# A change to a kernel

A Trainium2 kernel in Tile. Each change is traced through the code before it is run; then its result is given, and at the end why.

## The inputs

From the reference program:

~~~python
D_MODEL = 1024
BATCH = 1
SEQ = 256
DEPTH = 2
MIX_W = D_MODEL // 4
N_BRANCH = 4
CHUNK = 64
EPS = 1e-6
ROPE_BASE = 10000.0
CONV_K = 4
RET_HEADS = 4
RET_DK = MIX_W // RET_HEADS
RET_DV = MIX_W // RET_HEADS
SSD_HEADS = 4
SSD_P = MIX_W // SSD_HEADS
SSD_N = 128
SSD_GROUPS = 2
SSD_CONV_CH = MIX_W + 2 * SSD_GROUPS * SSD_N
GLA_HEADS = 4
GLA_DK = MIX_W // (2 * GLA_HEADS)
GLA_DV = MIX_W // GLA_HEADS
GLA_RANK = 16
GLA_TAU = 16.0
ML_HEADS = 4
ML_DK = MIX_W // ML_HEADS
ML_DV = MIX_W // ML_HEADS
D_FF = 2816
N_EXPERTS = 8
TOP_K = 2
EXPERT_FF = 2816
IN_SIZES = (
    MIX_W, MIX_W, MIX_W, MIX_W,
    MIX_W, SSD_CONV_CH, SSD_HEADS,
    GLA_HEADS * GLA_DK, GLA_HEADS * GLA_DK, MIX_W, MIX_W, GLA_RANK,
    2 * MIX_W, MIX_W, MIX_W, ML_HEADS, ML_HEADS,
    N_BRANCH * D_MODEL,
)
IN_COLS = sum(IN_SIZES)
Q_BLOCK = 128
NEG_INF = -1e30
MLA_HEADS = 8
QK_NOPE = 64
QK_ROPE = 32
V_HEAD = 64
Q_LORA = 256
KV_LORA = 128
ROPE_THETA = 10000.0
POOL_GROUPS = 4
def setup_inputs(seed=0):
    out = dict(first_inputs(seed))
    for name, value in second_inputs(seed + 1).items():
        if name != "x":
            out[name + "_2"] = value
    return out
def setup_inputs(seed=0):
    import zlib
    import numpy as np
    out = dict(_drawn_inputs(seed))
    spreads = {}
    factors = {'ret_norm_g': 4.864,
     'gla_norm_g': 2.789,
     'ml_conv_b': 3.07,
     'ml_b_i': 64.0,
     'ml_norm_g': 8.0,
     'g_cq_2': 5.71,
     'g_ckv_2': 3.471}
    for name, (base, spread) in spreads.items():
        noise = np.random.default_rng([zlib.crc32(name.encode()), seed]).standard_normal(out[name].shape)
        drawn = base * np.exp(spread * noise) if base else spread * noise
        out[name] = jnp.asarray(drawn.astype(out[name].dtype))
    for name, factor in factors.items():
        out[name] = (out[name] * factor).astype(out[name].dtype)
    return out
~~~

## The kernel

This version passes the check below. Parts that the changes do not touch are left out, as marked.

~~~python
from contextlib import ExitStack, contextmanager
import numpy as np
import concourse.bass as bass
import concourse.tile as tile
from concourse import mybir
F32 = mybir.dt.float32
F32R = mybir.dt.float32r
I32 = mybir.dt.int32
AF = mybir.ActivationFunctionType
ALU = mybir.AluOpType
AX = mybir.AxisListType
PSUM = bass.MemoryType.PSUM
D = 1024
S = 256
KD = D // 128
FF = 2816
NE = 8
EPS = 1e-6
NEG = -1e30
KH = 2
K2 = KH // 2
def const_tables():
# ... lines 23 to 33 left out
    ang = (t.astype(np.float32)[None, :] * np.tile(inv.astype(np.float32), 4)[:, None]).astype(np.float32)
# ... lines 35 to 59 left out
CBASE = ["U", "L", "ones", "before", "iota1"]
CONE = ["caus", "mneg", "qcos", "qsin", "kcos", "ksin", "gsub", "gblk", "hmask", "bmask"]
CTWO = ["mcos", "msin", "rcnt"]
def pack(parts):
    off, cols, n = {}, [], 0
    for name, a in parts:
        a = np.asarray(a)
        if a.shape[0] < 128:
            a = np.concatenate([a, np.zeros((128 - a.shape[0], a.shape[1]), a.dtype)], 0)
        off[name] = (n, a.shape[1])
        n += a.shape[1]
        cols.append(a)
    return np.ascontiguousarray(np.concatenate(cols, 1)), off
def fm(v):
    return np.ascontiguousarray(v.reshape(-1, 128).T)
def bc(v):
    return np.broadcast_to(v.reshape(1, -1), (128, v.size))
GAINS = [("mix_norm_g", 0), ("mix_norm_g", 1), ("ffn_norm_g", 0), ("ffn_norm_g", 1), ("final_norm_g", None),
# ... lines 78 to 100 left out
class Net:
    def __init__(self, ctx, tc, A, offs, stop=None):
        self.tc, self.nc, self.A, self.offs, self.stop = tc, tc.nc, A, offs, stop
        nc = tc.nc
        self.const = ctx.enter_context(tc.tile_pool(name="const", bufs=1))
        self.wp = ctx.enter_context(tc.tile_pool(name="wp", bufs=1))
        self.act = ctx.enter_context(tc.tile_pool(name="act", bufs=1))
        self.ps = ctx.enter_context(tc.tile_pool(name="ps", bufs=4, space=PSUM))
        lead = self.const.tile([128, A["lead"].shape[1]], F32, name="lead")
        self.x = [self.const.tile([128, D], F32, name=f"x{t}") for t in range(2)]
        self.xss = self.new_ss()
        self.cb = self.const.tile([128, A["cbase"].shape[1]], F32, name="cbase")
# ... lines 113 to 125 left out
        self.cone = self.const.tile([128, 1], F32, name="cone1")
        nc.vector.memset(self.cone, 1.0)
    def mm(self, name="mm"):
        return self.ps.tile([128, 512], F32, tag="mm", name=name)
    def sm(self, name="sm"):
        return self.ps.tile([128, 512], F32, tag="sm", name=name)
    def wload(self, src, width=512):
        nc = self.nc
        srcs = src if isinstance(src, list) else [src]
        k = srcs[0].shape[0] // 128
        n = sum(a.shape[1] for a in srcs)
        out = []
        with self.prio(WPRIO):
            raw = self.wp.tile([128, RAWCOLS], F32, tag="raw", name="raw", bufs=RAWBUFS)
            rv = raw[:, :k * n].rearrange("p (k c) -> p k c", k=k)
            c = 0
            for a in srcs:
                nc.sync.dma_start(rv[:, :, c:c + a.shape[1]], a.rearrange("(k p) c -> p k c", p=128))
                c += a.shape[1]
            for kk in range(k):
                row = []
                for c in range(0, n, width):
                    m = min(width, n - c)
                    hi = self.wp.tile([128, 512], F32R, tag="whi", name="whi", bufs=SPBUFS)
                    lo = self.wp.tile([128, 512], F32R, tag="wlo", name="wlo", bufs=SPBUFS)
                    self.split(hi[:, :m], lo[:, :m], rv[:, kk, c:c + m])
                    row.append((hi, lo))
                out.append(row)
        return out
    @contextmanager
    def prio(self, p):
        old = self.tc.cur_priority
        self.tc.cur_priority = p
        yield
        self.tc.cur_priority = old
    def mm3(self, out, a, b, start, stop):
        mm = self.nc.tensor.matmul
        mm(out, a[0], b[0], start=start, stop=False)
        mm(out, a[1], b[0], start=False, stop=False)
        mm(out, a[0], b[1], start=False, stop=stop)
    def split(self, hi, lo, src, scale=None):
        nc = self.nc
        if scale is None:
            nc.scalar.copy(hi, src)
            nc.vector.tensor_tensor(lo, src, hi.bitcast(F32), ALU.subtract)
        else:
            nc.scalar.activation(hi, src, AF.Copy, scale=scale)
            nc.vector.scalar_tensor_tensor(lo, src, scale, hi.bitcast(F32), ALU.mult, ALU.subtract)
    def rstd(self, ss, inv_n, pool, tag, mul=1.0):
        nc = self.nc
        n = ss.shape[-1]
        v, y, u, z = [pool.tile([128, n], F32, tag="rs" + tag + a, name="rs" + a, bufs=2) for a in "vyuz"]
# ... lines 178 to 190 left out
    def gain(self, src):
        g = self.T([128, D], "gain")
        with self.prio(CPRIO):
            self.nc.sync.dma_start(g, src.partition_broadcast(128))
        return g
    def sumsq(self, src, ss, junk):
        self.nc.scalar.activation(junk[:, :src.shape[-1]], src, AF.Square, accum_out=ss)
    def sq_half(self, src, ss, c, scale=1.0):
        junk = self.act.tile([128, 512], F32, tag="junk", name="junk", bufs=2)
        self.nc.scalar.activation(junk, src, AF.Square, scale=scale, accum_out=ss[:, c:c + 1])
    def new_ss(self):
        return [self.act.tile([128, 2], F32, tag=f"xss{t}", name="xss", bufs=2) for t in range(2)]
    def rstd_of(self, ss):
        s = self.act.tile([128, 1], F32, tag="nss", name="nss", bufs=2)
        self.tt(s, ss[:, 0:1], ss[:, 1:2], ALU.add)
        return self.rstd(s, 1.0 / D, self.act, "n")
    def norm_begin(self, g):
        self.ng = g
        self.nhT = [self.act.tile([128, KD, S], F32R, tag=f"hT{i}", name=f"hT{i}") for i in range(2)]
    def norm_tile(self, t):
        nc, hT, g = self.nc, self.nhT, self.ng
        ts = slice(t * 128, (t + 1) * 128)
        for q in range(0, KD, 4):
            p = self.sm("pT")
            for k in range(4):
                nc.tensor.transpose(p[:, k * 128:(k + 1) * 128], self.x[t][:, (q + k) * 128:(q + k + 1) * 128],
                                    self.ident)
            for k in range(4):
                self.split(hT[0][:, q + k, ts], hT[1][:, q + k, ts], p[:, k * 128:(k + 1) * 128],
                           g[:, q + k:q + k + 1])
    def norm_scale(self, rs=None, feat=True):
        nc = self.nc
        rr = self.act.tile([128, 4], F32, tag="rr", name="rr", bufs=2)
        if rs is None:
            s = self.act.tile([128, 2], F32, tag="nss2", name="nss2", bufs=2)
# ... lines 226 to 230 left out
        if feat:
            rb = self.act.tile([128, S], F32, tag="rb", name="rb", bufs=2)
            dg = self.act.tile([128, S], F32, tag="dg", name="dg")
# ... lines 234 to 242 left out
    def keep_t(self, out, p, t):
        self.nc.scalar.activation(out, p, AF.Copy, scale=self.r[t])
    def keep_f(self, out, p):
        n = p.shape[-1] // S
        rb = self.rb[:p.shape[0]]
        if n == 1:
            self.tt(out, p, rb, ALU.mult)
        else:
            self.tt(out.rearrange("p (a s) -> p a s", a=n), p.rearrange("p (a s) -> p a s", a=n),
                    rb.unsqueeze(1).to_broadcast([p.shape[0], n, S]), ALU.mult)
    def to_T(self, hT, h, t, n, scale=None):
        nc = self.nc
        for q in range(0, n, 4):
            m = min(4, n - q)
            p = self.sm("pT")
            for k in range(m):
                nc.tensor.transpose(p[:, k * 128:(k + 1) * 128], h[:, (q + k) * 128:(q + k + 1) * 128], self.ident)
            pv = p[:, :m * 128].rearrange("p (k i) -> p k i", k=m)
            self.split(hT[0][:, q:q + m, t * 128:(t + 1) * 128], hT[1][:, q:q + m, t * 128:(t + 1) * 128], pv,
                       scale)
    def tok(self, hT, k, t):
        return (hT[0][:, k, t * 128:(t + 1) * 128], hT[1][:, k, t * 128:(t + 1) * 128])
    def gemm(self, hT, src, parts, by_tile=False):
        nc = self.nc
        nK = src.shape[0] // 128
        outs = []
        for p in parts:
            if p[0] == "t":
                outs.append([self.mm(), self.mm()])
            else:
                outs.append(None)
        nf = sum(p[0] == "f" for p in parts)
        fb = self.fb = [self.mm() for _ in range((nf + 1) // 2)]
        j = 0
        for i, p in enumerate(parts):
            if p[0] == "f":
                outs[i] = fb[j // 2][:, (j % 2) * S:(j % 2 + 1) * S]
                j += 1
        if by_tile:
            ws = [self.wload(src[k0 * 128:(k0 + KH) * 128, :]) for k0 in range(0, nK, KH)]
            for t in range(2):
                for k in range(nK):
                    hi, lo = ws[k // KH][k % KH][0]
                    for p, o in zip(parts, outs):
                        cs = slice(p[1], p[1] + p[2])
                        self.mm3(o[t][:, :p[2]], self.tok(hT, k, t), (hi[:, cs], lo[:, cs]), k == 0, k == nK - 1)
            return outs
        for k0 in range(0, nK, KH):
            nk = min(KH, nK - k0)
            w = self.wload(src[k0 * 128:(k0 + nk) * 128, :])
            self.gemm_half(hT, w, k0, nk, nK, parts, outs)
        return outs
    def gemm_half(self, hT, w, k0, nk, nK, parts, outs):
        for kk in range(nk):
            k = k0 + kk
            hi, lo = w[kk][0]
            st, sp = k == 0, k == nK - 1
            jf = 0
            for p, o in zip(parts, outs):
                if p[0] == "t":
                    c0, n = p[1], p[2]
                    for t in range(2):
                        self.mm3(o[t][:, :n], self.tok(hT, k, t),
                                 (hi[:, c0:c0 + n], lo[:, c0:c0 + n]), st, sp)
                else:
                    self.mmf(o, p[1](hi), p[1](lo), hT, k, st and jf % 2 == 0, sp)
                    jf += 1
    def T(self, shape, tag, dt=F32, bufs=1):
        return self.mx.tile(shape, dt, tag=tag, name=tag, bufs=bufs)
    def slot(self, shape, name):
        return self.view(self.mx.tile([128, 512], F32, tag="slot", name=name, bufs=NSLOT), shape)
    def eslot(self, shape, name):
        return self.view(self.mx.tile([128, 512], F32, tag="eslot", name=name, bufs=NESLOT), shape)
    @staticmethod
    def view(t, shape):
        n = int(np.prod(shape[1:]))
        v = t[:shape[0], :n]
        if len(shape) == 3:
            return v.rearrange("p (a b) -> p a b", a=shape[1])
        if len(shape) == 4:
            return v.rearrange("p (a b c) -> p a b c", a=shape[1], b=shape[2])
        return v
    def P(self, name):
        o, w = self.offs[self.pp_name][name + str(self.layer)]
        return self.pp[:, o:o + w]
    def half(self, name):
        o, w = self.offs[self.pp_name][name + str(self.layer)]
        o -= self.offs[self.pp_name]["ssd_conv_b" + str(self.layer)][0]
        return self.convh[:, o:o + w]
    def tt(self, out, a, b, op):
        self.nc.vector.tensor_tensor(out, a, b, op)
    def silu2(self, out, src):
        self.nc.scalar.activation(out, src, AF.Tanh, scale=0.5)
        self.nc.vector.scalar_tensor_tensor(out, out, 1.0, src, ALU.add, ALU.mult)
    def log_sig_parts(self, z, tag, scale=1.0):
        nc = self.nc
        shp = list(z.shape)
        m0, e, ln = [self.T(shp, tag + n) for n in "mel"]
        nc.vector.tensor_scalar(m0, z, 0.0, scale, ALU.min, ALU.mult)
        nc.scalar.activation(e, z, AF.Abs)
        nc.scalar.activation(e, e, AF.Exp, scale=-1.0)
        nc.scalar.activation(ln, e, AF.Ln, bias=self.cone[:, 0:1])
        return m0, e, ln
    def conv_silu(self, src, w, b, taps, out):
        nc = self.nc
        acc = self.T([128, S], "cva", bufs=2)
        sg = self.T([128, S], "cvs", bufs=2)
        nc.scalar.activation(acc, src, AF.Identity, bias=b, scale=w[:, taps - 1:taps])
        for s in range(1, taps):
            nc.vector.scalar_tensor_tensor(acc[:, s:], src[:, :S - s], w[:, taps - 1 - s:taps - s],
                                           acc[:, s:], ALU.mult, ALU.add)
        nc.scalar.activation(sg, acc, AF.Tanh)
        nc.vector.scalar_tensor_tensor(out, sg, 1.0, acc, ALU.add, ALU.mult)
    def head_out(self, o, gate, g, tag, add=0.0):
        nc = self.nc
        sq = self.slot([128, 8, 64], "hsq")
        ss = self.T([128, 8], "hss", bufs=2)
        y = self.slot([128, 8, 64], "hy")
        o8 = o.rearrange("p (a d) -> p a d", d=64)
        nc.scalar.activation(sq, o8, AF.Square)
        nc.vector.tensor_reduce(ss, sq, AX.X, ALU.add)
        r = self.rstd(ss, 1.0 / 64, self.mx, "h", 0.5)
        self.tt(y, o8, r.unsqueeze(2).to_broadcast([128, 8, 64]), ALU.mult)
        yf = y.rearrange("p a d -> p (a d)")
        nc.vector.scalar_tensor_tensor(yf, gate, add, yf, ALU.add, ALU.mult)
        return self.br_T(y.rearrange("p (t a) d -> p t (a d)", t=2), g, 2, tag)
    def br_T(self, y, g, n, tag):
        nc = self.nc
        hl = [self.T([128, n, S], f"{tag}{i}", F32R) for i in range(2)]
        for q in range(0, n, 2):
            p = self.sm("pT")
            for k in range(2):
                for t in range(2):
                    nc.tensor.transpose(p[:, k * S + t * 128:k * S + t * 128 + 128],
                                        y[:, t, (q + k) * 128:(q + k + 1) * 128], self.ident)
            if g is None:
                pv = p.rearrange("p (k s) -> p k s", k=2)
                self.split(hl[0][:, q:q + 2, :], hl[1][:, q:q + 2, :], pv)
            else:
                for k in range(2):
                    self.split(hl[0][:, q + k, :], hl[1][:, q + k, :], p[:, k * S:(k + 1) * S],
                               g[:, q + k:q + k + 1])
        return hl
    def retention(self, qk, vg):
        nc, K = self.nc, self.K
# ... lines 388 to 447 left out
    def ssd(self, szp, xb, bcp, dt):
# ... lines 449 to 463 left out
        R = [self.slot([128, 4, 128], "sR") for _ in range(2)]
# ... lines 465 to 487 left out
        for blk in range(3):
# ... lines 489 to 494 left out
            G = self.slot([128, 2, 2, 128], "sG")
# ... lines 496 to 513 left out
        for t in range(2):
            self.sumsq(y[:, t], ss[:, t:t + 1], sm_[t])
        r = self.rstd(ss, 1.0 / 1024, self.mx, "s", 0.5)
        for t in range(2):
            nc.vector.tensor_scalar(y[:, t], y[:, t], r[:, t:t + 1], None, ALU.mult)
        return self.br_T(y, self.P("ssd_norm_g"), 2, "ys")
    def gla(self, qp, kp, vg, gap):
        nc, K, C = self.nc, self.K, self.C
# ... lines 522 to 533 left out
        m0, _, ln = self.log_sig_parts(p[:, :S], "gl", 1.0 / 16)
# ... lines 535 to 583 left out
        A = []
# ... lines 585 to 612 left out
    def mlstm(self, qkp, vo, lf, ip):
# ... lines 614 to 623 left out
        R = [self.slot([128, 4, 128], "mR") for _ in range(2)]
# ... lines 625 to 633 left out
        m = self.T([128, 2, 4], "mm_")
        mx = self.T([128, 3, 4], "mmx")
        nc.vector.tensor_copy(m.rearrange("p t h -> p (t h)"), pc[:, :8])
        mneg = K["mneg"].unsqueeze(1).to_broadcast([128, 4, 128])
        dms = []
        for blk in range(3):
# ... lines 640 to 645 left out
            else:
                nc.tensor.matmul(p, C["U"], R[blk // 2], start=True, stop=True)
                self.tt(dm, p.rearrange("p (h j) -> p h j", h=4), mneg, ALU.add)
            nc.vector.tensor_reduce(mx[:, blk], dm, AX.X, ALU.max)
            self.tt(m[:, (blk + 1) // 2], m[:, (blk + 1) // 2], mx[:, blk], ALU.max)
            dms.append(dm)
        nm = self.T([128, 2, 4], "mnm")
# ... lines 653 to 658 left out
        for t in range(2):
            nj = 128 * (t + 1)
            for par in range(2):
                p = self.sm()
                r0 = slice(64 * par, 64 * par + 64)
                for hh in range(2):
                    nc.tensor.matmul(p[:, hh * nj:hh * nj + nj], us[0][r0, hh, t * 128:t * 128 + 128], us[1][r0, hh, :nj],
                                     start=True, stop=True)
                pv = p[:, :2 * nj].rearrange("p (h j) -> p h j", h=2)
# ... lines 668 to 678 left out
        nc.scalar.activation(em, nm, AF.Exp)
        nc.vector.scalar_tensor_tensor(den, den, -1.0, den, ALU.mult, ALU.max)
        self.tt(den, den, em, ALU.max)
        nc.vector.reciprocal(den, den)
        sT = []
# ... lines 684 to 694 left out
        for h in range(4):
# ... lines 696 to 698 left out
            nc.tensor.matmul(o[:, os_], sT[2][:, h], v[1][:, hs], start=False, stop=True)
        hh = self.slot([128, 8, 64], "mh")
        self.tt(hh, o.rearrange("p (a d) -> p a d", d=64),
                den.rearrange("p t h -> p (t h)").unsqueeze(2).to_broadcast([128, 8, 64]), ALU.mult)
        return self.head_out(hh.rearrange("p a d -> p (a d)"), gate.rearrange("p t c -> p (t c)"),
                             self.P("ml_norm_g"), "ym", 1.0)
    def gates(self, wg):
        sig = []
        for c in range(2):
            o = self.gemm(self.hT, wg[:, c * 512:(c + 1) * 512], [("t", 0, 512)])[0]
            for t in range(2):
                g = self.T([128, 512], "gate", bufs=NGATE)
                self.nc.scalar.activation(g, o[t], AF.Tanh, scale=self.rh[t])
                sig.append(g)
        return sig
    def merge(self, sig, y, wbr, nk, merged, first, last):
        nc = self.nc
        ws = [self.wload(wbr[k0 * 128:(k0 + K2) * 128, :]) for k0 in range(0, nk, K2)]
        for t in range(2):
            for c in range(2):
                p = self.mm()
                for k in range(nk):
                    self.mm3(p, self.tok(y, k, t), ws[k // K2][k % K2][c], k == 0, k == nk - 1)
                g = sig[c * 2 + t]
                mt = merged[t][:, c * 512:(c + 1) * 512]
                if first:
                    nc.vector.scalar_tensor_tensor(mt, g, 1.0, p, ALU.add, ALU.mult)
                else:
                    nc.vector.scalar_tensor_tensor(g, g, 1.0, p, ALU.add, ALU.mult)
                    (nc.vector if last else nc.gpsimd).tensor_tensor(mt, mt, g, ALU.add)
# ... lines 729 to 732 left out
        def one(k, t, wt, cs=(0, 1)):
            for c in cs:
                self.mm3(ps[t][c], lhs(k, t), wt[0][c], k == 0, k == nK - 1)
        def row(k):
            return self.wload(w[k * 128:(k + 1) * 128, :])
# ... lines 738 to 752 left out
        def last(t, c):
            for k in range(tail, nK):
                one(k, t, ws[k - tail], (c,))
# ... lines 756 to 772 left out
    def adder(self, r=None):
        self.xss = self.new_ss()
        def done(t, c, p):
            xs = self.x[t][:, c * 512:(c + 1) * 512]
            if r is None:
                self.tt(xs, p, xs, ALU.add)
            else:
                self.nc.vector.scalar_tensor_tensor(xs, p, r[t], xs, ALU.mult, ALU.add)
            self.sq_half(xs, self.xss[t], c)
        return done
    def merged_out(self, merged, w, done, nxt, late):
        nc = self.nc
        mT = {}
        for t in range(2):
            for q in range(2):
                p = self.sm("pT")
                for k in range(4):
                    kk = q * 4 + k
                    nc.tensor.transpose(p[:, k * 128:(k + 1) * 128], merged[t][:, kk * 128:(kk + 1) * 128],
                                        self.ident)
                mT[t, q] = [self.eslot([128, 512], "mT").bitcast(F32R) for _ in range(2)]
                self.split(mT[t, q][0], mT[t, q][1], p, 0.5)
        ps = [[self.mm() for c in range(2)] for t in range(2)]
        def lhs(k, t):
            ks = slice(k % 4 * 128, k % 4 * 128 + 128)
            return mT[t, k // 4][0][:, ks], mT[t, k // 4][1][:, ks]
        self.accumulate(ps, lhs, w, done, nxt, late, HEAD)
    def mix1(self, l, nxt):
        nc, A = self.nc, self.A
        self.layer = l
        hT = self.hT
        W = A["w_in"][l]
        def blk(c0):
            return lambda w: w[:, c0:c0 + 128]
        self.load_consts(self.mx, CONE, "cone")
        self.convh = self.T([128, 50], "convh")
        o = self.offs["pone"][f"ssd_conv_b{l}"][0]
        nc.vector.tensor_scalar(self.convh, self.pp[:, o:o + 50], 0.5, None, ALU.mult)
        merged = [self.act.tile([128, D], F32, tag="h", name=f"mg{t}", bufs=2) for t in range(2)]
        y, sig = {}, {}
        def gates(n):
            sig[n] = self.gates(W[:, 3868 + n * 1024:3868 + (n + 1) * 1024])
        def merge(n, first=False):
            self.merge(sig[n], y[n], A["w_branch"][l, n], 2, merged, first, n == 0)
        gvg = self.gemm(hT, W[:, 2332:2844], [("t", 0, 512)], True)[0]
        gvgs = [self.eslot([128, 512], "gvgs") for _ in range(2)]
# ... lines 819 to 827 left out
        nc.scalar.copy(s12, p[:, :56].rearrange("p (t c) -> p t c", t=2))
        gq = self.T([128, S], "gq")
        gk = self.T([128, S], "gk")
        nc.vector.scalar_tensor_tensor(gq, o[1], 32.0 ** -0.5, self.rb, ALU.mult, ALU.mult)
        self.keep_f(gk, o[2])
        dt, lf, ip = self.small_logs([s12[:, t, 16:20] for t in range(2)], [s12[:, t, 20:28] for t in range(2)])
        y[2] = self.gla(gq, gk, gvgs, ga)
        self.gemm(hT, W[:, 2844:3356], [("f", blk(c)) for c in (0, 128, 256, 384)])
        mq = [self.eslot([128, 2, S], "mqr") for _ in range(2)]
        for i in range(2):
            self.keep_f(mq[i].rearrange("p a s -> p (a s)"), self.fb[i])
        ovo = self.gemm(hT, W[:, 3356:3868], [("t", 0, 512)])[0]
        vo = [self.eslot([128, 512], "mvo") for _ in range(2)]
        for t in range(2):
            self.keep_t(vo[t], ovo[t], t)
        y[3] = self.mlstm([mq[i // 2][:, i % 2] for i in range(4)], vo, lf, ip)
        gates(2)
        o = self.gemm(hT, W[:, 1024:1536], [("t", 0, 256), ("f", blk(256)), ("f", blk(384))])
# ... lines 846 to 869 left out
    def ffn(self, w1, w3, w2, done_of, nxt, late):
# ... lines 871 to 873 left out
        G = [self.T([128, FF // 128, S], f"G{i}", F32R) for i in range(2)]
# ... lines 875 to 887 left out
        for c0 in range(256, FF, 512):
            ps = [[self.mm(), self.sm()] for m in range(2)]
            for k0 in range(0, KD, KH):
                for m, w in enumerate((w1, w3)):
                    wt = self.wload(w[k0 * 128:(k0 + KH) * 128, c0:c0 + 512])
                    for kk in range(KH):
                        k = k0 + kk
                        hi, lo = wt[kk][0]
                        for b in range(4):
                            bs = slice(b * 128, b * 128 + 128)
# ... lines 898 to 906 left out
        py = [[self.mm() for c in range(2)] for t in range(2)]
        self.accumulate(py, lambda k, t: self.tok(G, k, t), w2, done_of(self.r), nxt, late)
    def mmf(self, o, wh, wl, hT, k, start, stop):
        mm = self.nc.tensor.matmul
        xh, xl = hT[0][:, k, :], hT[1][:, k, :]
        mm(o, wh, xh, start=start, stop=False, skip_group_check=True)
        mm(o, wl, xh, start=False, stop=False, skip_group_check=True)
        mm(o, wh, xl, start=False, stop=stop, skip_group_check=True)
    def ffn1(self, l, nxt):
        A = self.A
        self.ffn(A["ffn_w1"][0], A["ffn_w3"][0], A["ffn_w2"][0], self.adder, nxt, False)
    def swiglu(self, hT, w1, w3, w2, done):
        nc = self.nc
        G = [self.T([128, FF // 128, 128], f"G{i}", F32R, bufs=2) for i in range(2)]
        for c0 in range(0, FF, 512):
            n = min(512, FF - c0)
            ps = [self.mm() for m in range(2)]
            for k0 in range(0, KD, KH):
                for m, w in enumerate((w1, w3)):
                    wt = self.wload(w[k0 * 128:(k0 + KH) * 128, c0:c0 + n])
                    for kk in range(KH):
                        k = k0 + kk
                        hi, lo = wt[kk][0]
                        self.mm3(ps[m][:, :n], (hT[0][:, k], hT[1][:, k]), (hi[:, :n], lo[:, :n]),
                                 k == 0, k == KD - 1)
# ... lines 932 to 940 left out
        py = [[self.mm() for c in range(2)]]
        self.accumulate(py, lambda k, t: (G[0][:, k, :], G[1][:, k, :]), w2, done)
    def route(self, hT):
# ... lines 944 to 969 left out
        nc.vector.tensor_scalar(sel, sel, 1.5, None, ALU.is_lt)
        mx = self.T([128, 2], "lmx")
        nc.vector.tensor_reduce(mx, lg, AX.X, ALU.max)
        gate = self.T([128, 2, 8], "egate")
        self.tt(gate, lg, mx.unsqueeze(2).to_broadcast([128, 2, 8]), ALU.subtract)
        nc.scalar.activation(gate, gate, AF.Exp)
        self.tt(gate, gate, sel, ALU.mult)
        nc.vector.tensor_reduce(mx, gate, AX.X, ALU.add)
        nc.vector.reciprocal(mx, mx)
        self.tt(gate, gate, mx.unsqueeze(2).to_broadcast([128, 2, 8]), ALU.mult)
        p = self.sm()
        nc.tensor.matmul(p[:, 0:8], C["U"], sel[:, 0], start=True, stop=True)
# ... lines 982 to 987 left out
        cnt = self.T([128, 1], "cnt")
        nc.vector.tensor_reduce(cnt, p[:, 16:24], AX.X, ALU.max)
        ci = self.T([128, 1], "cnti", I32)
        nc.vector.tensor_copy(ci, cnt)
        return sel, gate, pos, ci
    def expert(self, e, base, hs, sel, gate, pos):
        nc, A = self.nc, self.A
        P = self.T([128, 2, 128], "oh", F32R, bufs=2)
        ps = pos
        if base:
            ps = self.T([128, 2, 8], "posb", bufs=2)
            nc.vector.tensor_scalar(ps, pos, -float(base), None, ALU.add)
        for t in range(2):
            nc.vector.tensor_scalar(P[:, t], self.C["iota1"], ps[:, t, e:e + 1], sel[:, t, e:e + 1],
                                    ALU.is_equal, ALU.mult)
        pP = self.sm("pT")
        for t in range(2):
            nc.tensor.transpose(pP[:, t * 128:t * 128 + 128], P[:, t].bitcast(F32), self.ident)
        PT = self.T([128, S], "ohT", F32R, bufs=2)
        nc.scalar.copy(PT, pP[:, :S])
        xg = self.T([128, D], "xg")
        for c in range(2):
            p = self.sm()
            cs = slice(c * 512, (c + 1) * 512)
            for t in range(2):
                for i in range(2):
                    nc.tensor.matmul(p, P[:, t], hs[t][i][:, cs], start=t + i == 0, stop=t + i == 2)
            nc.scalar.copy(xg[:, cs], p)
        gT = [self.T([128, KD, 128], f"xgT{i}", F32R) for i in range(2)]
        self.to_T(gT, xg, 0, KD)
        def done(_, c, py):
            yh = self.T([128, 512], "yeh", F32R)
            yl = self.T([128, 512], "yel", F32R)
            self.split(yh, yl, py)
            for t in range(2):
                p = self.sm()
                nc.tensor.matmul(p, PT[:, t * 128:t * 128 + 128], yh, start=True, stop=False)
                nc.tensor.matmul(p, PT[:, t * 128:t * 128 + 128], yl, start=False, stop=True)
                xs = self.x[t][:, c * 512:(c + 1) * 512]
                nc.vector.scalar_tensor_tensor(xs, p, gate[:, t, e:e + 1], xs, ALU.mult, ALU.add)
        self.swiglu(gT, A["moe_w1"][0, e], A["moe_w3"][0, e], A["moe_w2"][0, e], done)
    def moe(self, l):
# ... lines 1030 to 1033 left out
        for t in range(2):
            f = self.act.tile([128, D], F32, tag="h", name="h", bufs=2)
            h.append([self.T([128, D], f"hs{i}", F32R, bufs=2) for i in range(2)])
            nc.vector.scalar_tensor_tensor(f, self.x[t], self.r[t], g, ALU.mult, ALU.mult)
            self.split(h[t][0], h[t][1], f)
        for e in range(NE):
            self.expert(e, 0, h, sel, gate, pos)
        if OVERFLOW:
            with tc.If(nc.values_load(ci[0:1, 0:1], min_val=0, max_val=S) > CAP):
                for e in range(NE):
                    self.expert(e, 128, h, sel, gate, pos)
    def mla(self, cin, l):
        nc, A = self.nc, self.A
        K = self.K
        wq = [self.wload(A["w_uq"][l, k * 128:(k + 1) * 128, :], 384)[0] for k in range(2)]
        wkv = self.wload(A["w_ukv"][l])[0]
        cq = self.slot([128, 2, 256], "cq")
        ckv = self.slot([128, 2, 128], "ckv")
        ss = self.T([128, 4], "css")
        for t in range(2):
            self.sumsq(cin[t][:, :256], ss[:, t:t + 1], cq[:, t])
            self.sumsq(cin[t][:, 256:384], ss[:, 2 + t:3 + t], ckv[:, t])
        nc.vector.tensor_scalar(ss[:, 2:4], ss[:, 2:4], 2.0, None, ALU.mult)
        r = self.rstd(ss, 1.0 / 256, self.mx, "c")
        for t in range(2):
            nc.vector.tensor_scalar(cq[:, t], cin[t][:, :256], r[:, t:t + 1], None, ALU.mult)
            nc.vector.tensor_scalar(ckv[:, t], cin[t][:, 256:384], r[:, 2 + t:3 + t], None, ALU.mult)
        gq, gk = self.P("g_cq"), self.P("g_ckv")
        cqT = self.br_T(cq, gq, 2, "ycT")
        ckT = [self.T([128, S], f"ckT{i}", F32R) for i in range(2)]
        p = self.sm("pT")
        for t in range(2):
            nc.tensor.transpose(p[:, t * 128:t * 128 + 128], ckv[:, t], self.ident)
        self.split(ckT[0], ckT[1], p[:, :S], gk[:, 0:1])
        cos = K["mcos"].rearrange("p (t d) -> p t d", t=2)
        sin = K["msin"].rearrange("p (t d) -> p t d", t=2)
        def rope(dst, src, t, n):
            shp = [128, n, 16]
            c = cos[:, t].unsqueeze(1).to_broadcast(shp)
            s = sin[:, t].unsqueeze(1).to_broadcast(shp)
            w = self.T([128, 4, 4, 16], "rp", bufs=2)
            self.tt(w[:, 0, :n], src[:, :, 0:16], c, ALU.mult)
            self.tt(w[:, 1, :n], src[:, :, 16:32], s, ALU.mult)
            self.tt(w[:, 2, :n], src[:, :, 16:32], c, ALU.mult)
            self.tt(w[:, 3, :n], src[:, :, 0:16], s, ALU.mult)
            self.tt(dst[:, :, 0:16], w[:, 0, :n], w[:, 1, :n], ALU.subtract)
            self.tt(dst[:, :, 16:32], w[:, 2, :n], w[:, 3, :n], ALU.add)
        qT, kT, v = {}, {}, [self.slot([128, 8, 64], "mlv") for _ in range(2)]
        for t in range(2):
            kr = self.T([128, 1, 32], "krr", bufs=2)
            rope(kr, cin[t][:, 384:416].unsqueeze(1), t, 1)
            for hh in range(2):
                q = self.slot([128, 4, 96], "mq")
                kk = self.slot([128, 4, 96], "mk")
                p = self.sm()
                for k in range(2):
                    hi, lo = wq[k][hh]
                    self.mm3(p[:, :384], self.tok(cqT, k, t), (hi[:, :384], lo[:, :384]), k == 0, k == 1)
                nc.scalar.copy(q, p[:, :384].rearrange("p (h d) -> p h d", d=96))
                p = self.sm()
                tk = slice(t * 128, t * 128 + 128)
                self.mm3(p, (ckT[0][:, tk], ckT[1][:, tk]), wkv[hh], True, True)
                pv = p.rearrange("p (h d) -> p h d", d=128)
                nc.scalar.copy(kk[:, :, :64], pv[:, :, :64])
                nc.scalar.copy(v[t][:, 4 * hh:4 * hh + 4], pv[:, :, 64:])
                rope(q[:, :, 64:], q[:, :, 64:], t, 4)
                nc.gpsimd.tensor_copy(kk[:, :, 64:], kr.to_broadcast([128, 4, 32]))
                for dst, src in ((qT, q), (kT, kk)):
                    p = self.sm("pT")
                    for h in range(4):
                        nc.tensor.transpose(p[:96, h * 128:h * 128 + 128], src[:, h], self.ident)
                    d = dst[t, hh] = self.slot([96, 4, 128], "mT")
                    nc.scalar.copy(d, p[:96].rearrange("p (h i) -> p h i", h=4))
        scale = 96.0 ** -0.5
        mx = self.T([128, 2, 8], "smx")
        sums = self.T([128, 2, 8], "ssum")
        pT = {}
        for t in range(2):
            nj = 128 * (t + 1)
            per = 512 // nj
            for h0 in range(0, 8, per):
                p = self.sm()
                pv = p.rearrange("p (h j) -> p h j", h=per)
                for h in range(per):
                    for jt in range(t + 1):
                        hd = h0 + h
                        nc.tensor.matmul(pv[:, h, jt * 128:jt * 128 + 128], qT[t, hd // 4][:, hd % 4],
                                         kT[jt, hd // 4][:, hd % 4], start=True, stop=jt < t)
                    nc.tensor.matmul(pv[:, h, nj - 128:], self.mrow[:, 0:128], self.mrow[:, 128:256],
                                     start=False, stop=True)
                nc.vector.tensor_reduce(mx[:, t, h0:h0 + per], pv, AX.X, ALU.max)
                nc.vector.tensor_scalar(mx[:, t, h0:h0 + per], mx[:, t, h0:h0 + per], -scale, None, ALU.mult)
                pr = self.slot([128, 512], "prob")
                for h in range(per):
                    hd = h0 + h
                    nc.scalar.activation(pr[:, h * nj:h * nj + nj], pv[:, h], AF.Exp, bias=mx[:, t, hd:hd + 1],
                                         scale=scale, accum_out=sums[:, t, hd:hd + 1])
                pp = self.sm("pT")
                for a in range(4):
                    nc.tensor.transpose(pp[:, a * 128:a * 128 + 128], pr[:, a * 128:a * 128 + 128], self.ident)
                ppT = self.slot([128, 4, 128], "ppT")
                nc.scalar.copy(ppT.rearrange("p a i -> p (a i)"), pp)
                for a in range(4):
                    pT[t, h0 + a * 128 // nj, (a * 128 % nj) // 128] = ppT[:, a]
        nc.vector.reciprocal(sums, sums)
        yl = []
        for t in range(2):
            y = self.slot([128, 8, 64], "ya")
            o = self.sm("mlo")
            for h in range(8):
                for jt in range(t + 1):
                    nc.tensor.matmul(o[:, h * 64:h * 64 + 64], pT[t, h, jt], v[jt][:, h], start=jt == 0, stop=jt == t)
            self.tt(y, o.rearrange("p (h d) -> p h d", h=8), sums[:, t].unsqueeze(2).to_broadcast([128, 8, 64]),
                    ALU.mult)
            yl.append(y)
        yT = [self.T([128, 4, S], f"yaT{i}", F32R) for i in range(2)]
        for t in range(2):
            self.to_T(yT, yl[t].rearrange("p h d -> p (h d)"), t, 4)
        return yT
    def pool(self, z):
        nc, K = self.nc, self.K
        W = 16 + S
        acc = self.slot([128, 2, S], "zacc")
        zs = []
        for b in range(2):
            zp = self.slot([128, W], "zp")
            nc.vector.memset(zp[:, :16], 0.0)
            self.tt(zp[:, 16:], z[:, b], self.rb, ALU.mult)
            zs.append(zp)
        for b in range(2):
            lvl = zs[b]
            n = 2 if b == 0 else 4
            for i in range(n):
                w = 1 << i
                nx = self.slot([128, W], "zl")
                nc.vector.memset(nx[:, :16], 0.0)
                self.tt(nx[:, 16:], lvl[:, 16:], lvl[:, 16 - w:W - w], ALU.add)
                lvl = nx
                if i == n - 2:
                    nc.vector.tensor_copy(acc[:64, b], nx[:64, 16:])
                if i == n - 1:
                    nc.vector.tensor_copy(acc[64:, b], nx[64:, 16:])
        self.tt(acc, acc, K["rcnt"].rearrange("p (b s) -> p b s", b=2), ALU.mult)
        for b in range(2):
            self.tt(acc[:, b], acc[:, b], zs[b][:, 16:], ALU.subtract)
        bd = self.T([128, 2, 128], "pbd")
        nc.vector.memset(bd, 0.0)
        pw = self.P("pool_w").rearrange("p (b d) -> p b d", b=2)
        nc.vector.tensor_copy(bd[:64, :, :64], pw[:64])
        nc.vector.tensor_copy(bd[64:, :, 64:], pw[64:])
        y = [self.T([128, 2, S], f"yb{i}", F32R) for i in range(2)]
        p = self.sm()
        for b in range(2):
            nc.tensor.matmul(p[:, b * S:b * S + S], bd[:, b], acc[:, b], start=True, stop=True)
        for b in range(2):
            self.split(y[0][:, b], y[1][:, b], p[:, b * S:b * S + S], self.P("pool_scale")[:, b:b + 1])
        return y
    def sgu(self, u, v):
# ... lines 1192 to 1194 left out
        for t in range(2):
            self.sumsq(v[:, t], ss[:, t:t + 1], vn[:, t])
        r = self.rstd(ss, 1.0 / 256, self.mx, "g")
        for t in range(2):
            nc.vector.scalar_tensor_tensor(vn[:, t], v[:, t], r[:, t:t + 1], self.P("g_sgu"), ALU.mult, ALU.mult)
# ... lines 1200 to 1208 left out
        for t in range(2):
            for g in range(4):
                gs = slice(g * 64, g * 64 + 64)
                nc.vector.scalar_tensor_tensor(y[:, t, gs], p[:, t * 256 + g * 64:t * 256 + g * 64 + 64],
                                               self.P("sgu_b")[:, g:g + 1], u[:, t, gs], ALU.add, ALU.mult)
        return self.br_T(y, None, 2, "ycT")
    def convb(self, b, c, x):
        nc = self.nc
        z = self.slot([128, 2, S], "cz")
        acc = self.slot([128, 2, S], "cacc")
        self.tt(z, c, x, ALU.mult)
        w = self.P("conv_w").rearrange("p (b k) -> p b k", k=3)
        y = [self.T([128, 2, S], f"yd{i}", F32R) for i in range(2)]
        for i in range(2):
            nc.vector.tensor_scalar(acc[:, i], z[:, i], w[:, i, 2:3], None, ALU.mult)
            for s in (1, 2):
                nc.vector.scalar_tensor_tensor(acc[:, i, s:], z[:, i, :S - s], w[:, i, 2 - s:3 - s], acc[:, i, s:],
                                               ALU.mult, ALU.add)
        self.tt(acc, acc, b, ALU.mult)
        self.split(y[0], y[1], acc)
        return y
    def post_norm(self, g, last=False, r=None):
        nc = self.nc
        f = [self.act.tile([128, D], F32, tag="h", name=f"pn{t}", bufs=2) for t in range(2)]
# ... lines 1233 to 1251 left out
                        self.sq_half(xs, self.xss[t], c)
        return done
    def mix2(self, l, nxt):
        nc, A = self.nc, self.A
        self.layer = l
        hT = self.hT
        W = A["w_in_2"][l]
        def blk(c0):
            return lambda w: w[:, c0:c0 + 128]
        merged = [self.act.tile([128, D], F32, tag="h", name=f"mg{t}", bufs=2) for t in range(2)]
        y = {}
        br = {0: ("w_br_a", 4), 1: ("w_br_b", 2), 2: ("w_br_c", 2), 3: ("w_br_d", 2)}
        sig = {}
        def gates(n):
            sig[n] = self.gates(W[:, 1952 + n * 1024:1952 + (n + 1) * 1024])
        def merge(n, first=False):
            w, nk = br[n]
            self.merge(sig[n], y[n], A[w][l], nk, merged, first, n == 0)
        o = self.gemm(hT, W[:, 0:416], [("t", 0, 416)], True)[0]
        cin = [self.eslot([128, 416], "cin") for _ in range(2)]
        for t in range(2):
            self.keep_t(cin[t], o[t][:, :416], t)
        o = self.gemm(hT, W[:, 416:928], [("t", 256, 256), ("f", blk(0)), ("f", blk(128))])
        su = self.eslot([128, 2, 256], "su")
        sv = self.eslot([128, 2, 256], "sv")
        for t in range(2):
            self.keep_t(su[:, t], o[0][t][:, :256], t)
        y[1] = self.pool(self.fb[0].rearrange("p (b s) -> p b s", b=2))
        o = self.gemm(hT, W[:, 928:1440], [("t", 0, 256), ("f", blk(256)), ("f", blk(384))])
        for t in range(2):
            self.keep_t(sv[:, t], o[0][t][:, :256], t)
        cb = self.eslot([128, 2, S], "cvb")
        self.keep_f(cb.rearrange("p b s -> p (b s)"), self.fb[0])
        y[2] = self.sgu(su, sv)
        self.gemm(hT, W[:, 1440:1952], [("f", blk(c)) for c in (0, 128, 256, 384)])
        cc = self.eslot([128, 2, S], "cvc")
        self.keep_f(cc.rearrange("p b s -> p (b s)"), self.fb[0])
        rb2 = self.rb.unsqueeze(1).to_broadcast([128, 2, S])
        nc.gpsimd.tensor_tensor(cc, cc, rb2, ALU.mult)
        y[3] = self.convb(cb, cc, self.fb[1].rearrange("p (b s) -> p b s", b=2))
        y[0] = self.mla(cin, l)
        for n in (1, 2, 3, 0):
            gates(n)
            merge(n, n == 1)
        self.merged_out(merged, A["w_out_2"][l], self.post_norm(self.gain(A["g_post_mix"][l])), nxt, True)
    def ffn2(self, l, nxt):
        A = self.A
        g = self.gain(A["g_post_ffn"][l])
        self.ffn(A["w_ffn_gate"][l], A["w_ffn_up"][l], A["w_ffn_down"][l],
                 lambda r: self.post_norm(g, nxt is None and self.stop is None, r), nxt, True)
    def load_consts(self, pool, names, key):
        t = pool.tile([128, self.A[key].shape[1]], F32, name=key)
        self.nc.sync.dma_start(t, self.A[key])
        self.K = {n: t[:, self.offs[key][n][0]:sum(self.offs[key][n])] for n in names}
    def load_params(self, pool, key):
        self.pp = pool.tile([128, self.A[key].shape[1]], F32, name=key)
        self.nc.sync.dma_start(self.pp, self.A[key])
        self.pp_name = key
    def phase(self, name, f, *a):
        with self.tc.tile_pool(name=name, bufs=1) as self.mx:
            f(*a)
        return self.stop == name
    def finish(self):
        for t in range(2):
            self.nc.sync.dma_start(self.A["out"][t * 128:(t + 1) * 128, :], self.x[t])
    def first(self):
        tc, nc = self.tc, self.nc
        with tc.tile_pool(name="one", bufs=1) as pool:
            self.load_params(pool, "pone")
            L = self.L
            if self.phase("mix1_0", self.mix1, 0, L["ffn_norm_g0"]) or self.phase("ffn1_0", self.ffn1, 0,
                                                                                L["mix_norm_g1"]):
                return True
            if self.phase("mix1_1", self.mix1, 1, L["ffn_norm_g1"]) or self.phase("moe", self.moe, 1):
                return True
        return False
# ... lines 1328 to 1356 left out
    def second(self):
        with self.tc.tile_pool(name="two", bufs=1) as pool:
            self.load_params(pool, "ptwo")
            self.load_consts(pool, CTWO, "ctwo")
            self.mrow = pool.tile([1, 256], F32, name="mrow")
# ... lines 1362 to 1364 left out
            L = self.L
# ... lines 1366 to 1378 left out
                return self.finish()
            if self.phase("final", self.final_norm):
                return self.finish()
        self.second()
        if self.stop is not None:
            self.finish()
OVERFLOW = True
CAP = 128
RAWCOLS = 512 * KH
NSLOT = 12
NESLOT = 8
NGATE = 4
NPD = 4
RAWBUFS = 8
SPBUFS = 8
WPRIO = 5
XPRIO = -100000
CPRIO = -1
TAIL = 3
LATE = 4
HEAD = 3
_W = ["w_in", "w_branch", "w_out", "ffn_w1", "ffn_w3", "ffn_w2", "moe_w1", "moe_w3", "moe_w2", "mix_norm_g",
      "ffn_norm_g", "final_norm_g"]
# ... lines 1402 to 1426 left out
def build(tc, aps, offs, names, stop=None, only2=False):
    with ExitStack() as ctx:
        A = {k: aps[k] for k in ("lead", "cbase", "cone", "ctwo", "pone", "ptwo", "x", "out")}
        A.update({k: aps[v] for k, v in names.items()})
        net = Net(ctx, tc, A, offs, stop)
        net.only2 = only2
        net.run()
def kernel(**inputs):
# ... lines 1435 to 1439 left out
    for n, a in arr.items():
        feed[f"in_{n}"] = a
        aps[n] = nc.dram_tensor(f"in_{n}", a.shape, mybir.dt.from_np(a.dtype), kind="ExternalInput").ap()
    aps["out"] = nc.dram_tensor("out_x", (S, D), F32, kind="ExternalOutput").ap()
# ... lines 1444 to 1448 left out
~~~

## The check

Each version is built for the chip and then run in the instruction-level simulator with its race detector on. The run must end, and the outputs must be finite and agree with the reference within bounds. A version can fail by a data race, a semaphore race, a deadlock, NaN or inf, wrong values, a read of memory that it has not written, or a refusal by the build. The simulator fills memory that was never written with NaN and refuses most reads of bytes that still belong to an earlier tile. Tile gives a tile its slot at its first write; tiles of one tag take their slots in the order in which the code first writes them, while other ready work may be reordered; a deadlock over slots is found when the kernel is built. The race detector takes semaphore waits and drains, with what follows from them, as order. Queue order serves between TensorE's matmuls and transposes, except in the row-tile case below; on another engine it does not order a compute instruction's write after an earlier compute instruction's read, whatever the distance. It also counts as data races, when nothing orders them, two engines on one PSUM bank and 32-partition quadrant, reads included; two matmuls from different row tiles of one tiling mode into one bank and quadrant; and two Pool instructions in which different Q7 cores both read or both write the same 16 partitions, the cores being counted from each operand's start partition. A wait on an engine's compute instruction covers its earlier compute instructions. Most reads of SBUF or PSUM bytes last written under another tensor's name are refused, padding included.

## Change 1, to the kernel above

~~~diff
--- before.py
+++ after.py
@@ -310,7 +310,9 @@
     def T(self, shape, tag, dt=F32, bufs=1):
         return self.mx.tile(shape, dt, tag=tag, name=tag, bufs=bufs)
     def slot(self, shape, name):
-        return self.view(self.mx.tile([128, 512], F32, tag="slot", name=name, bufs=NSLOT), shape)
+        return self.view(self.mx.tile([128, 512], F32, tag="slot", name=name, bufs=self.nslot), shape)
+    def mslot(self, shape, name):
+        return self.view(self.mx.tile([128, 512], F32, tag="mslot", name=name, bufs=NMSLOT), shape)
     def eslot(self, shape, name):
         return self.view(self.mx.tile([128, 512], F32, tag="eslot", name=name, bufs=NESLOT), shape)
     @staticmethod
@@ -366,9 +368,9 @@
         yf = y.rearrange("p a d -> p (a d)")
         nc.vector.scalar_tensor_tensor(yf, gate, add, yf, ALU.add, ALU.mult)
         return self.br_T(y.rearrange("p (t a) d -> p t (a d)", t=2), g, 2, tag)
-    def br_T(self, y, g, n, tag):
-        nc = self.nc
-        hl = [self.T([128, n, S], f"{tag}{i}", F32R) for i in range(2)]
+    def br_T(self, y, g, n, tag, width=0):
+        nc = self.nc
+        hl = [self.T([128, max(n, width), S], f"{tag}{i}", F32R) for i in range(2)]
         for q in range(0, n, 2):
             p = self.sm("pT")
             for k in range(2):
@@ -804,6 +806,7 @@
         W = A["w_in"][l]
         def blk(c0):
             return lambda w: w[:, c0:c0 + 128]
+        self.nslot = NSLOT
         self.load_consts(self.mx, CONE, "cone")
         self.convh = self.T([128, 50], "convh")
         o = self.offs["pone"][f"ssd_conv_b{l}"][0]
@@ -1042,13 +1045,13 @@
             with tc.If(nc.values_load(ci[0:1, 0:1], min_val=0, max_val=S) > CAP):
                 for e in range(NE):
                     self.expert(e, 128, h, sel, gate, pos)
-    def mla(self, cin, l):
+    def mla_qkv(self, cin, l):
         nc, A = self.nc, self.A
         K = self.K
         wq = [self.wload(A["w_uq"][l, k * 128:(k + 1) * 128, :], 384)[0] for k in range(2)]
         wkv = self.wload(A["w_ukv"][l])[0]
-        cq = self.slot([128, 2, 256], "cq")
-        ckv = self.slot([128, 2, 128], "ckv")
+        cq = self.mslot([128, 2, 256], "cq")
+        ckv = self.mslot([128, 2, 128], "ckv")
         ss = self.T([128, 4], "css")
         for t in range(2):
             self.sumsq(cin[t][:, :256], ss[:, t:t + 1], cq[:, t])
@@ -1059,7 +1062,7 @@
             nc.vector.tensor_scalar(cq[:, t], cin[t][:, :256], r[:, t:t + 1], None, ALU.mult)
             nc.vector.tensor_scalar(ckv[:, t], cin[t][:, 256:384], r[:, 2 + t:3 + t], None, ALU.mult)
         gq, gk = self.P("g_cq"), self.P("g_ckv")
-        cqT = self.br_T(cq, gq, 2, "ycT")
+        cqT = self.br_T(cq, gq, 2, "yaT", 4)
         ckT = [self.T([128, S], f"ckT{i}", F32R) for i in range(2)]
         p = self.sm("pT")
         for t in range(2):
@@ -1078,13 +1081,13 @@
             self.tt(w[:, 3, :n], src[:, :, 0:16], s, ALU.mult)
             self.tt(dst[:, :, 0:16], w[:, 0, :n], w[:, 1, :n], ALU.subtract)
             self.tt(dst[:, :, 16:32], w[:, 2, :n], w[:, 3, :n], ALU.add)
-        qT, kT, v = {}, {}, [self.slot([128, 8, 64], "mlv") for _ in range(2)]
+        qT, kT, v = {}, {}, [self.mslot([128, 8, 64], "mlv") for _ in range(2)]
         for t in range(2):
             kr = self.T([128, 1, 32], "krr", bufs=2)
             rope(kr, cin[t][:, 384:416].unsqueeze(1), t, 1)
             for hh in range(2):
-                q = self.slot([128, 4, 96], "mq")
-                kk = self.slot([128, 4, 96], "mk")
+                q = self.mslot([128, 4, 96], "mq")
+                kk = self.mslot([128, 4, 96], "mk")
                 p = self.sm()
                 for k in range(2):
                     hi, lo = wq[k][hh]
@@ -1102,8 +1105,11 @@
                     p = self.sm("pT")
                     for h in range(4):
                         nc.tensor.transpose(p[:96, h * 128:h * 128 + 128], src[:, h], self.ident)
-                    d = dst[t, hh] = self.slot([96, 4, 128], "mT")
+                    d = dst[t, hh] = self.mslot([96, 4, 128], "mT")
                     nc.scalar.copy(d, p[:96].rearrange("p (h i) -> p h i", h=4))
+        return qT, kT, v
+    def mla(self, qT, kT, v):
+        nc = self.nc
         scale = 96.0 ** -0.5
         mx = self.T([128, 2, 8], "smx")
         sums = self.T([128, 2, 8], "ssum")
@@ -1123,7 +1129,7 @@
                                      start=False, stop=True)
                 nc.vector.tensor_reduce(mx[:, t, h0:h0 + per], pv, AX.X, ALU.max)
                 nc.vector.tensor_scalar(mx[:, t, h0:h0 + per], mx[:, t, h0:h0 + per], -scale, None, ALU.mult)
-                pr = self.slot([128, 512], "prob")
+                pr = self.mslot([128, 512], "prob")
                 for h in range(per):
                     hd = h0 + h
                     nc.scalar.activation(pr[:, h * nj:h * nj + nj], pv[:, h], AF.Exp, bias=mx[:, t, hd:hd + 1],
@@ -1131,14 +1137,14 @@
                 pp = self.sm("pT")
                 for a in range(4):
                     nc.tensor.transpose(pp[:, a * 128:a * 128 + 128], pr[:, a * 128:a * 128 + 128], self.ident)
-                ppT = self.slot([128, 4, 128], "ppT")
+                ppT = self.mslot([128, 4, 128], "ppT")
                 nc.scalar.copy(ppT.rearrange("p a i -> p (a i)"), pp)
                 for a in range(4):
                     pT[t, h0 + a * 128 // nj, (a * 128 % nj) // 128] = ppT[:, a]
         nc.vector.reciprocal(sums, sums)
         yl = []
         for t in range(2):
-            y = self.slot([128, 8, 64], "ya")
+            y = self.mslot([128, 8, 64], "ya")
             o = self.sm("mlo")
             for h in range(8):
                 for jt in range(t + 1):
@@ -1260,6 +1266,7 @@
             return lambda w: w[:, c0:c0 + 128]
         merged = [self.act.tile([128, D], F32, tag="h", name=f"mg{t}", bufs=2) for t in range(2)]
         y = {}
+        self.nslot = NSLOT2
         br = {0: ("w_br_a", 4), 1: ("w_br_b", 2), 2: ("w_br_c", 2), 3: ("w_br_d", 2)}
         sig = {}
         def gates(n):
@@ -1277,6 +1284,7 @@
         for t in range(2):
             self.keep_t(su[:, t], o[0][t][:, :256], t)
         y[1] = self.pool(self.fb[0].rearrange("p (b s) -> p b s", b=2))
+        qkv = self.mla_qkv(cin, l)
         o = self.gemm(hT, W[:, 928:1440], [("t", 0, 256), ("f", blk(256)), ("f", blk(384))])
         for t in range(2):
             self.keep_t(sv[:, t], o[0][t][:, :256], t)
@@ -1289,7 +1297,7 @@
         rb2 = self.rb.unsqueeze(1).to_broadcast([128, 2, S])
         nc.gpsimd.tensor_tensor(cc, cc, rb2, ALU.mult)
         y[3] = self.convb(cb, cc, self.fb[1].rearrange("p (b s) -> p b s", b=2))
-        y[0] = self.mla(cin, l)
+        y[0] = self.mla(*qkv)
         for n in (1, 2, 3, 0):
             gates(n)
             merge(n, n == 1)
@@ -1387,6 +1395,8 @@
 RAWCOLS = 512 * KH
 NSLOT = 12
 NESLOT = 8
+NSLOT2 = 6
+NMSLOT = 10
 NGATE = 4
 NPD = 4
 RAWBUFS = 8
~~~

### Trace

1. The hunks, in order.
   - `slot`: tag "slot" now takes `bufs=self.nslot`. New `mslot` has tag "mslot", [128,512] F32 (2 KiB per partition), `bufs=NMSLOT`.
   - `br_T`: new `width`, so tile shape becomes [128, max(n, width), S].
   - `mix1`: sets `self.nslot = NSLOT` (12).
   - `mla` becomes `mla_qkv`: `cq` and `ckv` move to "mslot".
   - `cqT` moves from tag "ycT" to "yaT" with width 4.
   - `mlv`, `mq`, `mk` move to "mslot".
   - `mT` moves to "mslot"; `qT, kT, v` are returned and `mla(qT, kT, v)` starts there.
   - `prob`, `ppT`, `ya` move to "mslot".
   - `mix2`: sets `self.nslot = NSLOT2` (6), calls `mla_qkv` after `pool`, and calls `mla(*qkv)` at the old place.
   - Constants: NSLOT2 = 6, NMSLOT = 10.

2. Is `self.nslot` set before every use? `mix1` sets it before its branches and `mix2` sets it before `self.pool`. `ffn`, `moe` and `route` are partly left out, but they run after a mixing phase and would find the attribute set. Among the names that the new `mla` body uses are `nc`, `self.T`, `self.sm`, `self.mslot`, `self.tt`, `self.to_T`, `self.mrow`, `self.ident`, `qT`, `kT` and `v`. `A`, `K` and `cin` are not read there, so no name is missing.

3. Does `br_T(cq, gq, 2, "yaT", 4)` clash with `yT = [self.T([128, 4, S], f"yaT{i}", F32R) ...]`? Both are [128,4,256] with one buffer. `cqT` has rows 0 and 1 written, and `self.tok(cqT, k, t)` reads only k = 0 and 1. Its last readers are the query matmuls in `mla_qkv`, traced before the later `yT`. No unwritten row is read, and the later tile can take the slot after the matmuls.

4. Does the 6-deep "slot" tag suffice for `pool`? Live are `zp` 0, `zp` 1 and `zacc`, plus `lvl` and `nx`: five at most. At b = 1, `lvl` starts as zs[1] and the chain again holds two `zl` tiles at a time. Five fit in six. `convb` holds `cz` and `cacc`. `sgu` is partly left out, so its count is not formed.

5. Do the moved weight loads fit? `wq` makes two `whi` tiles for each of two k rows (768 columns at width 384), and `wkv` makes two: six of SPBUFS = 8. Their readers all lie in `mla_qkv`, before the next `gemm` loads, so these six can be freed. The "mm" PSUM tiles of the second gemm are finished by `keep_t` and `pool`, neither of which needs `mla_qkv`.

6. Space: "slot" goes from 12 to 6 tiles (minus 12 KiB) and "mslot" adds 10 (20 KiB), so the phase grows by 8 KiB. "ycT" stays for `sgu`. The widths of `lead`, `ptwo` and other tiles are left out, so the total cannot be formed and no refusal is claimed.

7. "mslot" occupancy in `mla_qkv`. `cq` and `ckv` are two tiles, finished after the transposes. `v` holds two, the second from its first write at t = 1, until the end of attention. Each (t, hh) makes `mq`, `mk` and two `mT`.
   - (0,0): v 1 + q, kk 2 leaves room, with cq and ckv possibly still held: five. Two `mT` make seven.
   - (0,1): v 1 + mT 2 + q, kk 2, then two more `mT`: fits.
   - (1,1): v 2 + mT 6 + q, kk 2 = 10. The query `mT` is first written by `nc.scalar.copy(d, ...)`, after the transposes that read `q`, so `q` can be released to it. `mT` for the keys takes `kk`'s slot likewise.
   At the end all ten slots are occupied: v 2, qT 4, kT 4. The projection part completes.

8. Attention at t = 0: nj = 128, per = 4.
   - h0 = 0: the scores read qT[0,0] and kT[0,0]. qT[0,0] has no later reader, since t = 1 reads qT[1,·]. `pr` takes that slot. The transposes read `pr` into `pp`, `pr` ends, and `ppT` takes the slot.
   - h0 = 4: the same with qT[0,1].
   After t = 0, the ten slots hold v 2, kT[0,0], kT[0,1], kT[1,0], kT[1,1], qT[1,0], qT[1,1], and two `ppT`.

9. Can any of those ten be freed before the next `pr`? t = 1 has nj = 256, per = 2, so h0 runs 0, 2, 4, 6. At h0 = 0 the scores use heads 0 and 1.
   - qT[1,0], kT[0,0], kT[1,0] are read again at h0 = 2 for heads 2 and 3 (`hd // 4` = 0).
   - qT[1,1], kT[0,1], kT[1,1] are read at h0 = 4 and 6.
   - v and both t = 0 `ppT` are read only by `nc.tensor.matmul(o[:, h * 64:h * 64 + 64], pT[t, h, jt], v[jt][:, h], ...)` in the last loop.
   All ten have a reader still to come. `pr` at t = 1, h0 = 0 is an eleventh tile and its first write, the `AF.Exp` activation, has no slot.

10. Could reordering let a later reader go first and free one? The scores for h0 = 2 read nothing of `pr`. They write `p = self.sm()`, tag "sm", which comes in code after `pp = self.sm("pT")` of h0 = 0, also tag "sm". `pp` is first written by a transpose that reads `pr`, which is stuck. Tiles of one tag are first written in code order, so the h0 = 2 scores cannot start ahead of `pp`, whether or not a PSUM slot is free. The same holds for h0 = 4 and 6. The output matmuls write `o = self.sm("mlo")`, later still in "sm". No independent path frees a slot.

11. The earlier version as a check on the count: twelve slots gave 10 + `pr` = 11 at this point. `ppT` then took a slot as `pr` ended, leaving one for h0 = 2, whose scores free qT[1,0], kT[0,0] and kT[1,0]. The need is eleven, which 12 met and NMSLOT = 10 does not. The tiles in the count come from the printed `mla` alone; the left-out functions do not use "mslot", since the diff introduces it and all its calls are in view.

12. The remaining places. The new allocations change no engine operands: `nc.gpsimd.tensor_copy(kk[:, :, 64:], ...)` still works from SBUF to SBUF. `cin` is written by `keep_t` before `mla_qkv` reads it, and `self.K` and `self.P` come from loads in `second`, before the phases. The six "eslot" tiles cin 2, su, sv, cvb and cvc stay under eight. Nothing here is met earlier as a fault.

13. Weighing: the cycle in steps 9 and 10 does not depend on timing. `pr` waits for a slot; each slot waits for a reader that writes a later "sm" tile; those wait behind `pp`, which waits for `pr`. It is a slot deadlock, expected when the kernel is built. The unformed space total and the hidden `sgu` slot count are lesser doubts. The forecast is a deadlock.

Verdict before the run: it deadlocks (chance of passing: 4 in 100).

### Result

The version deadlocked.

~~~text
DeadlockException: Deadlock detected!
Tile prob_29589 (needed by I-29590, InstActivation from kernel.py::1135) is waiting for a slot of tag 'mslot' of pool 'mix2_0' (bufs=10); all of that tag's slots are held by mT_29058, mT_29096, mT_29135, mT_29142, mT_29173, mT_29180, mlv_29012, mlv_29013, ppT_29555, ppT_29578.
Tile whi_30769 (needed by I-30771, InstTensorCopy from kernel.py::169) is waiting for a slot of tag 'whi' (without tag= or offset=, a tile's tag is its name) of pool 'wp' (bufs=8); all of that tag's slots are held by whi_30621, whi_30625, whi_30631, whi_30635, whi_30641, whi_30645, whi_30651, whi_30655.
Tile raw_31091 (needed by I-31092, InstDMACopy from kernel.py::143) is waiting for a slot of tag 'raw' (without tag= or offset=, a tile's tag is its name) of pool 'wp' (bufs=8); all of that tag's slots are held by raw_30767, raw_30777, raw_30787, raw_30833, raw_30855, raw_30865, raw_30875, raw_30885.
If the tiles on a line above must be live at the same time, raise bufs= for their tag or give some of them another tag.
  line 1454, in kernel: with tile.TileContext(nc, schedule_with_timeline_sim=True) as tc:
~~~

## Trying a fix

Steps 9 and 10 found it: prob_29589 is the eleventh tile; the ten holders are six mT, two mlv and two ppT. The whi and raw waits follow. The repair gives prob its slot without an mslot reader finishing; the idle "slot" tag does so without added space.

~~~diff
--- before.py
+++ after.py
@@ -1130,5 +1130,5 @@
                 nc.vector.tensor_reduce(mx[:, t, h0:h0 + per], pv, AX.X, ALU.max)
                 nc.vector.tensor_scalar(mx[:, t, h0:h0 + per], mx[:, t, h0:h0 + per], -scale, None, ALU.mult)
-                pr = self.mslot([128, 512], "prob")
+                pr = self.slot([128, 512], "prob")
                 for h in range(per):
                     hd = h0 + h
~~~

The first t = 1 prob no longer waits on mslot. Its ppT may find ten held, but pp can be written, so the h0 = 2 scores can run and free qT[1,0], kT[0,0] and kT[1,0]. Later ppT and ya peak at ten. Earlier "slot" users finish without attention. No slot count grows. The hidden sgu count and the change's own 8 KiB remain risks, but a pass is likely. Chance of passing: 84 in 100.

The patched version passed the check.

The pass bears out that the first t = 1 `prob` needs a slot outside the ten held; it also shows that ten "mslot" slots suffice for the rest. It ran in the simulator, not on a chip. The patch cures the fault for the check and adds no space, but `prob` is again tied to code order behind the "slot" tiles of `sgu` and `convb`.

## Why change 1 failed

The deciding rule, from the check's text, is that a tile needs a free slot at its first write and that tiles of one tag are first written in code order, so a later "sm" tile cannot overtake `pp` to free one. Before the change, attention drew on twelve slots of tag "slot", whose other users did not wait for attention, so `prob` still found one free.

On a chip. The build stops while the instructions are being ordered, so no program exists and nothing reaches a chip.

The trace in hindsight. The forecast was right, and steps 9 and 10 decided it.

Step 11 also holds. The older attention shared tag "slot" with other users, such as `cz` and `cacc`, but their last readers do not depend on attention, so they could be released. One of twelve slots was then left, as the step says.

The patched version keeps ten "mslot" slots and puts `prob` in one of the six of "slot", which fits the need of eleven at that point. Its pass settles two doubts: the space of step 6, since the sizes of both tags are those of the change, and the unseen `sgu` of step 4, which runs with six slots.

To carry over. When tiles are moved to another tag or `bufs` changes, count at each first write, through every loop trip, the tiles whose remaining readers cannot run until the new tile is written, and add one for the new tile. Here all ten count at the first t = 1 `prob`. A tile whose last reader can still run first does not count: in the patched version the first t = 1 `ppT` can wait for the h0 = 2 scores.
